# A change to a kernel

A Trainium2 kernel in Tile. Each change is traced through the code before it is run; then its result is given, and at the end why.

## The inputs

From the reference program:

~~~python
D_MODEL = 1024
BATCH = 1
SEQ = 256
DEPTH = 1
CHUNK = 64
Q_BLOCK = 128
ATT_WIDTH = D_MODEL // 2
ATT_HEAD_DIM = 64
ATT_HEADS = ATT_WIDTH // (2 * ATT_HEAD_DIM)
LRU_WIDTH = D_MODEL - ATT_WIDTH
LRU_BLOCKS = 8
LRU_BLOCK_DIM = LRU_WIDTH // LRU_BLOCKS
LRU_C = 8.0
CONV_WIDTH = 4
IN_COLS = 3 * ATT_WIDTH + 2 * LRU_WIDTH
N_EXPERTS = 32
TOP_K = 4
D_EXPERT = D_MODEL
SWIGLU_LIMIT = 7.0
SWIGLU_ALPHA = 1.702
EXPERT_BLOCK = 256
ALPHA = (2.0 * DEPTH) ** 0.25
BETA = (8.0 * DEPTH) ** -0.25
LN_EPS = 1e-5
SUBLN_EPS = 1e-5
kernel_name = "hybrid_diffattn_rglru_moe_deepnorm"
~~~

The reference program's inputs, by name, type and shape:

~~~text
x: float32 [1, 256, 1024]
ln0_g: float32 [1024]
ln0_b: float32 [1024]
w_in: float32 [1, 1024, 2560]
conv_w: float32 [1, 4, 512]
conv_b: float32 [1, 512]
w_rg_a: float32 [1, 8, 64, 64]
b_rg_a: float32 [1, 8, 64]
w_rg_x: float32 [1, 8, 64, 64]
b_rg_x: float32 [1, 8, 64]
lru_lambda: float32 [1, 512]
lam_q1: float32 [1, 64]
lam_k1: float32 [1, 64]
lam_q2: float32 [1, 64]
lam_k2: float32 [1, 64]
subln_g: float32 [1, 128]
w_out: float32 [1, 1024, 1024]
ln1_g: float32 [1, 1024]
ln1_b: float32 [1, 1024]
w_router: float32 [1, 1024, 32]
b_router: float32 [1, 32]
w_gu: float32 [1, 32, 1024, 2048]
b_gu: float32 [1, 32, 2048]
w_down: float32 [1, 32, 1024, 1024]
b_down: float32 [1, 32, 1024]
ln2_g: float32 [1, 1024]
ln2_b: float32 [1, 1024]
~~~

## The kernel

This version passes the check below. Parts that the changes do not touch are left out, as marked.

~~~python
import math
from contextlib import ExitStack
import concourse.bass as bass
import concourse.tile as tile
from concourse import mybir
from concourse._compat import with_exitstack
from concourse.masks import make_identity
F32 = mybir.dt.float32
F32R = mybir.dt.float32r
I32 = mybir.dt.int32
AF = mybir.ActivationFunctionType
OP = mybir.AluOpType
AX = mybir.AxisListType
ENG = mybir.EngineType
P = 128
D = 1024
T = 256
NT = T // P
KT = D // P
H = 4
NE = 32
CAP = 64
OCAP = 32
ALPHA = 2.0 ** 0.25
EPS = 1e-5
LAM_INIT = 0.8 - 0.6 * math.exp(-0.0)
BIG = 1e30
NW1 = 6
NW2 = 3
# ... lines 30 to 38 stand in the diff
@with_exitstack
def trunk(ctx, tc, x, ln0_g, ln0_b, w_in, conv_w, conv_b, w_rg_a, b_rg_a, w_rg_x, b_rg_x,
          lru_lambda, lam_q1, lam_k1, lam_q2, lam_k2, subln_g, w_out, ln1_g, ln1_b,
          w_router, b_router, w_gu, b_gu, w_down, b_down, ln2_g, ln2_b, out, dbg=None, nexp=NE):
    nc = tc.nc
    ctx.enter_context(tc.manual_schedule(engines={ENG.PE}))
    V, A, PE, G, SP = nc.vector, nc.scalar, nc.tensor, nc.gpsimd, nc.sync
    PSUM = bass.MemoryType.PSUM
    def show(name, ap):
        if dbg and name in dbg:
            nc.gpsimd.dma_start(dbg[name], ap)
    keep = ctx.enter_context(tc.tile_pool(name="keep", bufs=1))
    wpool = ctx.enter_context(tc.tile_pool(name="wpool", bufs=NW1))
    sb, sa, sr = ExitStack(), ExitStack(), ExitStack()
    pb = sb.enter_context(tc.tile_pool(name="pb", bufs=1, side="right"))
    pr = sr.enter_context(tc.tile_pool(name="pr", bufs=1, side="right"))
    pa = sa.enter_context(tc.tile_pool(name="pa", bufs=1))
    s1p, s2p = ExitStack(), ExitStack()
    psp = s1p.enter_context(tc.tile_pool(name="psp", bufs=4, space=PSUM, side="right"))
    pss = s2p.enter_context(tc.tile_pool(name="pss", bufs=2, space=PSUM))
    wpool2 = []
    def f32(ap):
        return ap.bitcast(F32)
    def ps1(name):
        return psp.tile([P, 512], F32, tag="ps", name=name)
    def ps2(name):
        return pss.tile([P, 2, 512], F32, tag="sc", name=name)
    acc = [keep.tile([P, D], F32, name=f"acc{t}") for t in range(NT)]
    def kunit(t, name, shape=(P, D)):
        return keep.tile(list(shape), F32, tag=f"K{t}", name=name)
    def unit(tag, name, shape=(P, 4, T), dtype=F32):
        return pa.tile(list(shape), dtype, tag=tag, name=name)
    def wtile(name, pool=0):
        return (wpool, *wpool2)[pool].tile([P, 4096], F32, tag=f"w{pool}", name=name)
    def load_in(c, parts):
        w = wtile(f"win{c}").rearrange("p (j n) -> p j n", j=KT)
        src = w_in[0][:, c * 512:(c + 1) * 512].rearrange("(j p) n -> p j n", p=P)
        n = KT // parts
        for i in range(parts):
            SP.dma_start(w[:, i * n:(i + 1) * n], src[:, i * n:(i + 1) * n])
        return w
    def load_out(c):
        w = wtile(f"wout{c}").rearrange("p (j n) -> p j n", j=4)
        SP.dma_start(w, w_out[0][c * 512:(c + 1) * 512, :].rearrange("(j p) n -> p j n", p=P))
# ... lines 83 to 94 stand in the diff
    xt = [kunit(t, f"x{t}") for t in range(NT)]
# ... lines 96 to 126 stand in the diff
    SP.dma_start(wr, w_router[0].rearrange("(j p) e -> p j e", p=P))
    br = pb.tile([1, NE], F32, name="br")
    SP.dma_start(br, b_router)
    bgu = keep.tile([P, 512], F32, name="bgu")
    for q in range(4):
        SP.dma_start(bgu[q * 32:(q + 1) * 32, :], b_gu[0][:, q * 512:(q + 1) * 512])
    g1b = pb.tile([P, D], F32, name="g1b")
    b1b = pb.tile([P, D], F32, name="b1b")
    bcast(g1b, ln1_g)
    bcast(b1b, ln1_b)
    wout[1] = load_out(1)
    nchunk = [0]
    W = {}
    def load_chunk():
        i = nchunk[0]
        nchunk[0] += 1
        e, c = divmod(i, 6)
        if e >= nexp:
            return
        r = i % (NW1 + NW2 + NW3)
        w = wtile(f"we{e}_{c}", 0 if r < NW1 else 1 if r < NW1 + NW2 else 2)
        if c < 4:
            v = w.rearrange("p (j n) -> p j n", j=2)
            s = w_gu[0, e][c * 256:(c + 1) * 256, :].rearrange("(j p) n -> p j n", p=P)
            SP.dma_start(v, s)
        else:
            v = w.rearrange("p (g j n) -> p g j n", g=2, j=2)
            s = w_down[0, e].rearrange("(g c j p) n -> p g c j n", g=2, c=2, p=P)[:, :, c - 4]
            if e == nexp - 1 and c == 5:
                for j in range(2):
                    for g in range(2):
                        SP.dma_start(v[:, g, j], s[:, g, j])
            else:
                for g in range(2):
                    SP.dma_start(v[:, g], s[:, g])
        W[e, c] = v
    for _ in range(NW1):
        load_chunk()
    ident = keep.tile([P, P], F32, name="ident")
    make_identity(nc, ident)
    warm = keep.tile([P, 1], F32, name="warm")
    eps_t = keep.tile([P, 1], F32, name="eps_t")
    V.memset(eps_t, EPS)
    zero_t = keep.tile([P, 1], F32, name="zero_t")
    V.memset(zero_t, 0.0)
# ... lines 172 to 178 stand in the diff
           allow_small_or_imprecise_dtypes=True)
    before = pb.tile([P, P], F32, name="before")
    G.memset(before, 1.0)
    G.affine_select(out=before, in_=before, pattern=[[1, P]], compare_op=OP.is_gt, fill=0.0,
                    base=0, channel_multiplier=-1)
    iota2 = keep.tile([P, 2, CAP], F32, name="iota2")
    G.iota(iota2, pattern=[[0, 2], [1, CAP]], base=0, channel_multiplier=0,
           allow_small_or_imprecise_dtypes=True)
    def ln_finish(st, name, pool):
        mv = pool.tile([P, 2], F32, tag="mv", bufs=2, name=f"mv_{name}")
        V.bn_aggr(mv, st)
        rs = pool.tile([P, 1], F32, tag="rs", bufs=2, name=f"rs_{name}")
        i = A.activation(rs, mv[:, 1:2], AF.Sqrt, bias=eps_t, scale=1.0)
        V.reciprocal(rs, rs)
        return mv, rs, i
    def split(hi, src, lo, eng=None, act=True):
        if act:
            A.activation(hi, src, AF.Copy)
        else:
            V.tensor_copy(hi, src)
        (eng or V).tensor_sub(lo, src, f32(hi))
    def small_transpose(dst, src, ps, rows):
# ... lines 201 to 207 stand in the diff
            hi, lo = [t.rearrange("p (j n) -> p j n", j=2) for t in pieces(f"{c}_{jp}")]
            split(hi, win[c][:, 2 * jp:2 * jp + 2], lo, G if jp in LOP[c] else V)
            halves[c, jp] = hi, lo
    def split_out(c):
        for j in range(4):
# ... lines 213 to 226 stand in the diff
        for h in range(2):
            V.bn_stats(st[:, h], xt[t][:, h * 512:(h + 1) * 512])
        mv, rs, _ = ln_finish(st, f"ln0_{t}", pa)
# ... lines 230 to 237 stand in the diff
                A.activation(tmp[:, j], pst[k2][:, j], AF.Identity, bias=gb[:, 1, k:k + 1], scale=gb[:, 0, k:k + 1])
            else:
# ... lines 240 to 246 stand in the diff
        return (hi[:, j, ms], xh[:, k]), (hi[:, j, ms], xo[:, k]), (lo[:, j, ms], xh[:, k])
    def proj(c, ps, ks, ms=(0, 1, 2, 3)):
        for k in ks:
            for m in ms:
                for i, (a, b) in enumerate(passes(c, k // 2, k % 2, k, m)):
                    PE.matmul(ps[m // 2][:, m % 2], a, b, start=k == 0 and m % 2 == 0 and i == 0,
# ... lines 253 to 339 stand in the diff
    for h in range(2):
# ... lines 341 to 361 stand in the diff
        sc = ps2(f"sc{h}")
        for qt in range(NT):
            for m in range(2):
                ms = slice(m * 64, (m + 1) * 64)
                PE.matmul(sc[:, m, qt * P:qt * 256 + P], qT[ms, h, qt * P:(qt + 1) * P],
                          kT[ms, h, :P * (qt + 1)], start=True, stop=True)
        s = pa.tile([P, 2, 384], F32, tag="s", bufs=SB, name=f"s{h}")
        sm[h] = s
        V.scalar_tensor_tensor(s, distm[:, None, :].to_broadcast([P, 2, 384]), -(2.0 ** (-8.0 * (h + 1) / H)),
                               sc[:, :, :384], op0=OP.mult, op1=OP.add)
        mx = pa.tile([P, 2, 2], F32, tag="mx", bufs=2, name=f"mx{h}")
        zs = pa.tile([P, 2, 2], F32, tag="zs", bufs=2, name=f"zs{h}")
        for qt in range(NT):
            V.tensor_reduce(mx[:, qt], s[:, :, cols[qt]], axis=AX.X, op=OP.max, negate=True)
        for qt in range(NT):
            for m in range(2):
                sm["exp"] = A.activation(s[:, m, cols[qt]], s[:, m, cols[qt]], AF.Exp, bias=mx[:, qt, m:m + 1],
                                         scale=1.0, accum_out=zs[:, qt, m:m + 1])
        V.reciprocal(zs, zs)
        V.tensor_scalar(zs[:, :, 1], zs[:, :, 1], lam, None, op0=OP.mult)
        for qt in range(NT):
# ... lines 383 to 439 stand in the diff
    cwb = pb.tile([P, 2, NE], F32, name="cwb")
    G.tensor_mul(wrg, wr, gb1[:, 0, :, None].to_broadcast([P, KT, NE]))
# ... lines 442 to 459 stand in the diff
    reco = unit("B", "reco", dtype=F32R)
    with tc.issue_after(msq.ins):
        for h in range(2):
            hs = slice(2 * h, 2 * h + 2)
            A.activation(gl[:, hs], gps[h], AF.Gelu_apprx_tanh)
            V.tensor_mul(rec[:, hs], rec[:, hs], gl[:, hs])
            split(rech[:, hs], rec[:, hs], reco[:, hs])
    show("rec", rec)
    split_out(1)
    ps = ps2("cw_ps")[:, 0]
    PE.matmul(ps[:, :2 * NE], ones, wsum, start=True, stop=False, skip_group_check=True)
    PE.matmul(ps[:, NE:2 * NE], ones[0:1, :], br, start=False, stop=True, skip_group_check=True)
    V.tensor_copy(cwb, ps[:, :2 * NE].rearrange("p (a b) -> p a b", a=2))
    mix = [[ps1(f"mix{t}_{n}") for n in range(2)] for t in range(NT)]
    def out_mm(t, n, h, o, hl, first, last):
        ts, ns = slice(t * P, (t + 1) * P), slice(n * 512, (n + 1) * 512)
        for i, (a, b) in enumerate(((h[:, ts], hl[0][:, ns]), (o[:, ts], hl[0][:, ns]), (h[:, ts], hl[1][:, ns]))):
            PE.matmul(mix[t][n], a, b, start=first and i == 0, stop=last and i == 2)
    for j in range(4):
# ... lines 479 to 508 stand in the diff
    L, m8, rem = [], [], []
    def top4(t, ps, mv, rs):
        nm, lb = small("nm", t, 1), small("lb", t, NE)
        l, m, gt, eq, cs, r = (small(n, t, w) for n, w in
                               (("L", NE), ("m8", 8), ("gt", NE), ("eq", NE), ("cs", NE), ("rem", 2)))
        L.append(l), m8.append(m), rem.append(r)
        V.tensor_scalar(nm, mv[:, 0:1], rs, -1.0, op0=OP.mult, op1=OP.mult)
        V.scalar_tensor_tensor(lb, cwb[:, 0], nm, cwb[:, 1], op0=OP.mult, op1=OP.add)
        V.scalar_tensor_tensor(l, ps, rs, lb, op0=OP.mult, op1=OP.add)
        show(f"logits{t}", l)
        V.max(m, l)
        V.tensor_scalar(gt, l, m[:, 3:4], None, op0=OP.is_gt)
        V.tensor_reduce(r[:, 0:1], gt, axis=AX.X, op=OP.add)
        V.tensor_scalar(r[:, 0:1], r[:, 0:1], -1.0, 4.0, op0=OP.mult, op1=OP.add)
        V.tensor_scalar(eq, l, m[:, 3:4], None, op0=OP.is_equal)
        V.tensor_tensor_scan(cs, ones[:, :NE], eq, 0.0, op0=OP.mult, op1=OP.add)
        V.scalar_tensor_tensor(eq, cs, r[:, 0:1], eq, op0=OP.is_le, op1=OP.mult)
        V.tensor_add(sel[:, t], gt, eq)
    def normal(t, mv, rs):
        V.tensor_scalar(n1[t], acc[t], mv[:, 0:1], rs, op0=OP.subtract, op1=OP.mult)
        G.tensor_mul(acc[t], n1[t], g1b)
        G.tensor_add(acc[t], acc[t], b1b)
        show(f"x1_{t}", acc[t])
    out_rec(0, 0)
    residual(0, 0)
    out_rec(0, 1)
    residual(0, 1)
    mv0, rs0, _ = ln_finish(st1[0], "ln1_0", pb)
    out_rec(1, 0)
# ... lines 538 to 551 stand in the diff
    normal(1, mv1, rs1)
    pos = [ps1(f"pos{t}")[:, :NE] for t in range(NT)]
    PE.matmul(pos[0], before, sel[:, 0], start=True, stop=True)
    PE.matmul(pos[1], ones, sel[:, 0], start=True, stop=False)
    PE.matmul(pos[1], before, sel[:, 1], start=False, stop=True)
    for t in range(NT):
        V.scalar_tensor_tensor(posm[:, t], pos[t], 1.0, sel[:, t], op0=OP.add, op1=OP.mult)
        V.tensor_scalar(posm[:, t], posm[:, t], -1.0, None, op0=OP.add)
    with tc.issue_after(sq1.ins):
        for t in range(NT):
            V.tensor_scalar(m8[t][:, 4:5], m8[t][:, 0:1], -1.0, None, op0=OP.mult)
            A.activation(L[t], L[t], AF.Exp, bias=m8[t][:, 4:5], scale=1.0)
            V.tensor_mul(L[t], L[t], sel[:, t])
            V.tensor_reduce(rem[t][:, 1:2], L[t], axis=AX.X, op=OP.add)
            V.reciprocal(rem[t][:, 1:2], rem[t][:, 1:2])
            V.tensor_scalar(gate[:, t], L[t], rem[t][:, 1:2], None, op0=OP.mult)
    ps = ps1("cnt_ps")
    for t in range(NT):
        PE.matmul(ps[0:1, :NE], ones[:, 0:1], sel[:, t], start=t == 0, stop=t == NT - 1)
    cnt = keep.tile([1, NE], I32, name="cnt")
    cpad = keep.tile([1, NE + 2], F32, name="cpad")
    cmax = keep.tile([1, NE + 1], I32, name="cmax")
    V.memset(cpad, 0.0)
    V.tensor_copy(cnt, ps[0:1, :NE])
    V.tensor_copy(cpad[:, 1:NE + 1], ps[0:1, :NE])
    V.tensor_tensor(cmax, cpad[:, 0:NE + 1], cpad[:, 1:NE + 2], op=OP.max)
    show("gate", gate)
    show("posm", posm)
    show("cnt", cnt)
    sa.close()
# ... lines 582 to 588 stand in the diff
    loop = ExitStack()
    wpool2.append(ctx.enter_context(tc.tile_pool(name="wpool3", bufs=NW3, reuse_waits="tile")))
# ... lines 591 to 599 stand in the diff
        n = len(es) * width
        S = wk.tile([P, NT, n], F32, tag=f"S{tag}", bufs=bufs, name=f"S{es[0]}")
        for t in range(NT):
            for i in range(len(es)):
                eng.tensor_scalar(S[:, t, i * width:(i + 1) * width], iota2[:, 0, 0:width], pm[:, t, i:i + 1],
                                  None, op0=OP.is_equal)
        xg = wk.tile([P, KT, n], F32, tag=f"xg{tag}", bufs=bufs, name=f"xg{es[0]}")
        return S, xg
    def gather_mm(S, xg, half):
        n = S.shape[-1]
        ps = mc("xg_ps")
        ks = range(half * 4, half * 4 + 4)
        for k in ks:
            for t in range(NT):
                PE.matmul(ps[:, (k % 4) * n:(k % 4 + 1) * n], n1[t][:, k * P:(k + 1) * P], S[:, t],
                          start=t == 0, stop=t == NT - 1)
        for k in ks:
            o, s = xg[:, k], ps[:, (k % 4) * n:(k % 4 + 1) * n]
            g, b = gb1[:, 0, k:k + 1], gb1[:, 1, k:k + 1]
            if half:
                V.tensor_scalar(o, s, g, b, op0=OP.mult, op1=OP.add)
            else:
                A.activation(o, s, AF.Identity, bias=b, scale=g)
# ... lines 623 to 653 stand in the diff
        ps = mc(f"actT_ps{e}")
        for c in range(2):
            PE.transpose(ps[:, c * P:(c + 1) * P], g[:, (2 * b + c) * P:(2 * b + c + 1) * P], ident)
        A.activation(at, ps[:, :2 * P].rearrange("p (c n) -> p c n", c=2), AF.Copy)
    def gtile(e):
        return wk.tile([P, 512], F32, tag="g", name=f"g{e}")
    def down_mm(e, at, w, tag, bufs):
        ng = P // w
        n = D // ng
        nb = KT // ng
        ps = pdn.tile([P, 512], F32, tag="dn", name=f"y{e}")
        for c in range(nb):
            for q in range(ng):
                k = q * nb + c
                for g in range(ng):
                    PE.matmul(ps[g * w:(g + 1) * w, :n], at[:, c, q * w:(q + 1) * w],
                              W[e, 4 + k % 4 // 2][:, k // 4, k % 2, g * n:(g + 1) * n],
                              start=c == 0 and q == 0, stop=c == nb - 1 and q == ng - 1, skip_group_check=True)
        y = wk.tile([P, n], F32, tag="y" + tag, bufs=bufs, name=f"ysb{e}")
        A.activation(y, ps[:, :n], AF.Copy)
        return y
    def gate_t(e, w, pm, eng, tag, bufs):
        sg = wk.tile([P, NT, P], F32, tag="sgate" + tag, bufs=bufs, name=f"sgate{e}")
        for t in range(NT):
            if w == CAP:
                eng.tensor_scalar(sg[:, t], iota2.rearrange("p a b -> p (a b)"), pm[:, t, 0:1],
                                  gate[:, t, e:e + 1], op0=OP.is_equal, op1=OP.mult)
            else:
                for g in range(P // w):
                    eng.tensor_scalar(sg[:, t, g * w:(g + 1) * w], iota2[:, 0, 0:w], pm[:, t, 0:1],
                                      gate[:, t, e:e + 1], op0=OP.is_equal, op1=OP.mult)
        ps = mc(f"gt_ps{e}")
        for t in range(NT):
            PE.transpose(ps[:, t * P:(t + 1) * P], sg[:, t], ident)
        gt = wk.tile([P, T], F32, tag="gtT" + tag, bufs=bufs, name=f"gtT{e}")
        A.activation(gt, ps[:, :T], AF.Copy)
        return gt
    def combine(e, w, y, gt):
        n = y.shape[-1]
        for t in range(NT):
            for g0 in range(0, P // w, 2):
                pp = [mc(f"cb{e}_{t}_{g0 + g}") for g in range(2)]
                for g in range(2):
                    gs = slice((g0 + g) * w, (g0 + g + 1) * w)
                    PE.matmul(pp[g][:, :n], gt[gs, t * P:(t + 1) * P], y[gs, :], start=True, stop=True)
                for g in range(2):
                    ns = slice((g0 + g) * n, (g0 + g + 1) * n)
                    V.tensor_add(acc[t][:, ns], acc[t][:, ns], pp[g][:, :n])
    def shifted(e, i):
        pm = wk.tile([P, NT, 1], F32, tag="pm", name=f"pm{e}_{i}")
        V.tensor_scalar(pm, posm[:, :, e:e + 1], -float(CAP + i * OCAP), None, op0=OP.add)
        return pm
    def more_up(e, i, aof):
        S, xg = gather([e], OCAP, shifted(e, i), V, "o", 1)
        for half in range(2):
            gather_mm(S, xg, half)
        g = gtile(e)
        swiglu(e, gu_mm(e, xg, 0, OCAP), 0, g)
# ... lines 712 to 715 left out
    def levels(cv, f, e, aof):
        with tc.If(cv > CAP, preferred_fallthrough_block=False):
# ... lines 718 to 741 left out
    def start_acc():
# ... lines 743 to 745 left out
        for t in range(NT):
# ... lines 747 to 749 left out
            for n in range(2):
                ns = slice(n * 512, (n + 1) * 512)
# ... lines 752 to 761 left out
        ps = gu_mm(e, xgs[gi][1], gj * CAP, CAP)
# ... lines 763 to 775 left out
        at = wk.tile([P, 4, P], F32, tag="actT", name=f"actT{e}")
# ... lines 777 to 783 left out
    fin = ctx.enter_context(tc.tile_pool(name="fin", bufs=1, side="right", reuse_waits="tile"))
# ... lines 785 to 788 left out
    of = out.rearrange("b (t p) d -> p (b t) d", p=P)
    for t in range(NT):
# ... lines 791 to 793 left out
        mv, rs, _ = ln_finish(st, f"ln2_{t}", fin)
        for n in range(2):
            ns = slice(n * 512, (n + 1) * 512)
# ... lines 797 to 804 left out
def kernel(**inputs):
# ... lines 806 to 812 left out
    for name in _INS:
        a = _np.ascontiguousarray(inputs[name])
        arrays[f"in_{name}_dram"] = a
        args.append(nc.dram_tensor(f"in_{name}_dram", a.shape, _mybir.dt.from_np(a.dtype), kind="ExternalInput").ap())
    for i, (shape, dtype) in enumerate(_OUTS):
        dt = _mybir.dt.from_np(_np.dtype(dtype))
        args.append(nc.dram_tensor(f"out_{i}_dram", shape, dt, kind="ExternalOutput").ap())
# ... lines 820 to 823 left out
~~~

## The check

Each version is built for the chip and then run in the instruction-level simulator with its race detector on. The run must end, and the outputs must be finite and agree with the reference within bounds. A version can fail by a data race, a semaphore race, a deadlock, NaN or inf, wrong values, a read of memory that it has not written, or a refusal by the build. The simulator fills memory that was never written with NaN and refuses most reads of bytes that still belong to an earlier tile. Tile gives a tile its slot at its first write; tiles of one tag take their slots in the order in which the code first writes them, while other ready work may be reordered; a deadlock over slots is found when the kernel is built.

## Change 1, to the kernel above

~~~diff
--- before.py
+++ after.py
@@ -30,9 +30,9 @@
 NW3 = 1
 EARLY = 3
 NOF = (T - CAP) // OCAP
-WARM = 8
-SB = 3
-LOP = ((1, 3), (1, 3), (1, 3), (0, 3), (1, 3), (1, 3), (1, 3))
+WARM = (8, 6, 3, 8)
+SB = 4
+LOP = ((0, 2, 3), (1, 3), (1, 3), (0, 1, 3), (0, 1, 2, 3), (0, 2), (1,))
 RING = 1024
 TKW = dict(schedule_with_timeline_sim=True)
 GROUPS = [[e, e + 1] for e in range(0, NE, 2)]
@@ -83,12 +83,16 @@
         return w
     def bcast(tile, row):
         SP.dma_start(tile, row.to_broadcast([P, D]))
-    rows_d = pa.tile([16, P], F32, name="rows_d")
+    tmps = [pa.tile([P, 2, T], F32, tag="s", bufs=SB, name=f"xn{k2}") for k2 in range(SB)]
+    distm = pa.tile([P, 384], F32, name="distm")
+    lamt = unit("U4", "lamt", (1, 6, 64))
+    lamr, lam2 = lamt[:, 0:4], lamt[:, 4:6]
+    wg = unit("W", "wg", (P, 2, 4, P))
+    xo = unit("xo", "xo", (P, KT, T), F32R)
+    rows_d = pa.tile([16, P], F32, tag="rows", name="rows_d")
     rows_c = pa.tile([32, P], F32, name="rows_c")
-    rows_1 = pa.tile([16, P], F32, name="rows_1")
+    rows_1 = pa.tile([16, P], F32, tag="rows", name="rows_1")
     row_s = pa.tile([1, P], F32, name="row_s")
-    lamt = unit("U2", "lamt", (1, 6, 64))
-    lamr, lam2 = lamt[:, 0:4], lamt[:, 4:6]
     for i, r in enumerate((ln0_g, ln0_b)):
         SP.dma_start(rows_d[8 * i:8 * i + 8, :], r.rearrange("(k c) -> k c", c=P))
     xf = x.rearrange("b (t p) d -> p (b t) d", p=P)
@@ -96,31 +100,30 @@
     for t in range(NT):
         SP.dma_start(xt[t], xf[:, t])
     win, wout = {}, {}
-    win[3] = load_in(3, 4)
+    win[0] = load_in(0, 4)
+    win[1] = load_in(1, 2)
+    for i, l in enumerate((lam_q1, lam_k1, lam_q2, lam_k2)):
+        SP.dma_start(lamr[:, i, :], l)
+    win[3] = load_in(3, 2)
     SP.dma_start(rows_c[0:16, :], conv_w[0].rearrange("w (b c) -> (w b) c", c=P))
     SP.dma_start(rows_c[16:20, :], conv_b.rearrange("o (b c) -> (o b) c", c=P))
     SP.dma_start(rows_c[20:24, :], b_rg_a[0].rearrange("(b two) d -> b (two d)", two=2))
     SP.dma_start(rows_c[24:28, :], b_rg_x[0].rearrange("(b two) d -> b (two d)", two=2))
     SP.dma_start(rows_c[28:32, :], lru_lambda.rearrange("o (b c) -> (o b) c", c=P))
-    win[0] = load_in(0, 2)
-    wg = unit("W", "wg", (P, 2, 4, P))
     G.memset(wg, 0.0)
     for i, w in enumerate((w_rg_a, w_rg_x)):
         s = w[0].rearrange("(b two) c d -> two c b d", two=2)
         for g in range(2):
             SP.dma_start(wg[g * 64:(g + 1) * 64, i, :, g * 64:(g + 1) * 64], s[g])
+    for i, r in enumerate((ln1_g, ln1_b)):
+        SP.dma_start(rows_1[8 * i:8 * i + 8, :], r[0].rearrange("(k c) -> k c", c=P))
+    SP.dma_start(row_s, subln_g)
+    win[2] = load_in(2, 2)
     lnb = []
     for r, n, tag in ((ln0_g, "g0b", "A"), (ln0_b, "b0b", "B")):
         b = unit(tag, n, (P, D))
         bcast(b, r[None, :])
         lnb.append(b)
-    win[1] = load_in(1, 2)
-    for i, l in enumerate((lam_q1, lam_k1, lam_q2, lam_k2)):
-        SP.dma_start(lamr[:, i, :], l)
-    for i, r in enumerate((ln1_g, ln1_b)):
-        SP.dma_start(rows_1[8 * i:8 * i + 8, :], r[0].rearrange("(k c) -> k c", c=P))
-    SP.dma_start(row_s, subln_g)
-    win[2] = load_in(2, 2)
     win[4] = load_in(4, 2)
     wout[0] = load_out(0)
     wr = pb.tile([P, KT, NE], F32, name="wr")
@@ -172,7 +175,6 @@
     A.activation(warm, eps_t, AF.Sqrt)
     ones = keep.tile([P, P], F32, name="ones")
     G.memset(ones, 1.0)
-    distm = pa.tile([P, 384], F32, name="distm")
     G.iota(distm[:, 0:128], pattern=[[-1, 128]], base=0, channel_multiplier=1,
            allow_small_or_imprecise_dtypes=True)
     G.iota(distm[:, 128:384], pattern=[[-1, 256]], base=128, channel_multiplier=1,
@@ -201,7 +203,7 @@
         PE.matmul(ps[:, :rows], src, ident[:rows, :rows], start=True, stop=True)
         V.tensor_copy(dst, ps[:, :rows])
     def pieces(name):
-        return [pr.tile([P, 1024], F32R, tag=tag, bufs=4, name=f"{tag}{name}") for tag in ("hi", "lo")]
+        return [pr.tile([P, 1024], F32R, tag=tag, bufs=n, name=f"{tag}{name}") for tag, n in (("hi", 4), ("lo", 3))]
     halves = {}
     def split_in(c):
         for jp in range(4):
@@ -213,14 +215,17 @@
             hi, lo = pieces(f"o{c}_{j}")
             split(hi, wout[c][:, j], lo, G if j in LOP[5 + c] else V)
             halves[5 + c, j] = hi, lo
-    for i in range(WARM):
-        PE.matmul(ps2(f"warm{i}")[:, 0, :P], ident, ident, start=True, stop=True)
+    wps = [ps2(f"warm{i}")[:, 0] for i in range(2)]
+    def busy(n):
+        for i in range(n):
+            PE.matmul(wps[0][:, :P], ident, ident, start=True, stop=True)
+    busy(WARM[0])
     gb = pa.tile([P, 2, KT], F32, name="gb")
-    small_transpose(gb.rearrange("p r k -> p (r k)"), rows_d, ps2("gb_ps")[:, 0], 16)
+    small_transpose(gb.rearrange("p r k -> p (r k)"), rows_d, wps[1], 16)
+    busy(WARM[1])
     hold = pr.tile([P, 1024], F32R, tag="hi", bufs=4, name="hold")
     V.memset(f32(hold[:, 0:1]), 0.0)
     xh = pr.tile([P, KT, T], F32R, tag="xh", name="xh")
-    xo = unit("xo", "xo", (P, KT, T), F32R)
     pst = [psp.tile([P, 2, T], F32, tag="ps", name=f"xT{k2}") for k2 in range(4)]
     for t in range(NT):
         st = pa.tile([P, 2, 6], F32, tag="st", bufs=2, name=f"st0_{t}")
@@ -230,8 +235,9 @@
         V.tensor_scalar(xt[t], xt[t], mv[:, 0:1], rs, op0=OP.subtract, op1=OP.mult)
         for k in range(KT):
             PE.transpose(pst[k // 2][:, k % 2, t * P:(t + 1) * P], xt[t][:, k * P:(k + 1) * P], ident)
+        busy(WARM[2 + t])
     for k2 in range(4):
-        tmp = pa.tile([P, 2, T], F32, tag="s", bufs=SB, name=f"xn{k2}")
+        tmp = tmps[k2] if k2 < SB else pa.tile([P, 2, T], F32, tag="s", bufs=SB, name=f"xn{k2}")
         for j in range(2):
             k = 2 * k2 + j
             if k2 % 2 == 0:
@@ -240,7 +246,7 @@
                 V.tensor_scalar(tmp[:, j], pst[k2][:, j], gb[:, 0, k:k + 1], gb[:, 1, k:k + 1],
                                 op0=OP.mult, op1=OP.add)
         sl = slice(2 * k2, 2 * k2 + 2)
-        split(xh[:, sl], tmp, xo[:, sl], G if k2 == 3 else V, act=k2 % 2 == 1)
+        split(xh[:, sl], tmp, xo[:, sl], act=k2 % 2 == 0)
     def passes(c, jp, j, k, m):
         hi, lo = halves[c, jp]
         ms = slice(m * P, (m + 1) * P)
@@ -253,87 +259,17 @@
                               stop=k == KT - 1 and i == 2, skip_group_check=True)
     def pj(c):
         return [psp.tile([P, 2, T], F32, tag="ps", name=f"pj{c}_{h}") for h in range(2)]
-    split_in(3)
-    xl = unit("U1", "xl", (P, 4, T + 3))
-    V.memset(xl[:, :, 0:3], 0.0)
-    ps = pj(3)
-    proj(3, ps, range(KT))
-    for h in range(2):
-        A.activation(xl[:, 2 * h:2 * h + 2, 3:], ps[h], AF.Copy)
-    pc = pa.tile([P, 8, 4], F32, name="pc")
-    small_transpose(pc.rearrange("p r b -> p (r b)"), rows_c, ps2("pc_ps")[:, 0], 32)
     split_in(0)
-    for t in range(NT):
-        G.tensor_mul(acc[t], xt[t], lnb[0])
-        G.tensor_add(acc[t], acc[t], lnb[1])
-        show(f"xn{t}", acc[t])
-    xc = unit("U4", "xc")
-    for b in range(4):
-        V.tensor_scalar(xc[:, b], xl[:, b, 3:3 + T], pc[:, 3, b:b + 1], pc[:, 4, b:b + 1], op0=OP.mult, op1=OP.add)
-        for w in range(3):
-            V.scalar_tensor_tensor(xc[:, b], xl[:, b, w:w + T], pc[:, w, b:b + 1], xc[:, b],
-                                   op0=OP.mult, op1=OP.add)
-    show("xc", xc)
     qT = unit("U3", "qT")
     ps = pj(0)
     proj(0, ps, range(KT))
     for h in range(2):
         A.activation(qT[:, 2 * h:2 * h + 2], ps[h], AF.Copy, scale=0.125)
-    r_t = unit("A", "r_t")
-    i_t = unit("B", "i_t")
-    for which, dst, bi in ((0, r_t, 5), (1, i_t, 6)):
-        for h in range(2):
-            ps = psp.tile([P, 2, T], F32, tag="ps", name=f"gate{which}_{h}")
-            for m in range(2):
-                PE.matmul(ps[:, m], wg[:, which, 2 * h + m], xc[:, 2 * h + m], start=True, stop=True)
-            for m in range(2):
-                b = 2 * h + m
-                sig = A.activation(dst[:, b], ps[:, m], AF.Sigmoid, bias=pc[:, bi, b:b + 1])
-    csp = pa.tile([P, 4], F32, name="csp")
-    e1 = pa.tile([P, 4], F32, name="e1")
-    s1 = pa.tile([P, 4], F32, name="s1")
-    z1 = pa.tile([P, 4], F32, name="z1")
-    h1 = pa.tile([P, 4], F32, name="h1")
-    ncsp = pa.tile([P, 4], F32, name="ncsp")
-    lams = pa.tile([1, 2], F32, name="lams")
-    lam1 = pa.tile([1, 1], F32, name="lam1")
-    lam = pa.tile([P, 1], F32, name="lam")
-    V.scalar_tensor_tensor(e1, pc[:, 7], -1.0, pc[:, 7], op0=OP.mult, op1=OP.max)
-    V.tensor_mul(lam2, lamr[:, 0::2, :], lamr[:, 1::2, :])
-    V.tensor_reduce(lams, lam2, axis=AX.X, op=OP.add)
-    with tc.issue_after(sig.ins):
-        A.activation(e1, e1, AF.Exp, scale=-1.0)
-        A.activation(lams, lams, AF.Exp)
-    G.tensor_scalar(s1, e1, 2.0, None, op0=OP.add)
-    V.reciprocal(s1, s1)
-    G.tensor_mul(s1, s1, e1)
-    G.tensor_mul(z1, s1, s1)
-    G.memset(h1, 1.0 / 17)
-    for n in (15, 13, 11, 9, 7, 5, 3, 1):
-        G.tensor_mul(h1, h1, z1)
-        G.tensor_scalar(h1, h1, 1.0 / n, None, op0=OP.add)
-    G.tensor_mul(h1, h1, s1)
-    G.tensor_scalar(h1, h1, 2.0, None, op0=OP.mult)
-    G.tensor_scalar(csp, pc[:, 7], -1.0, 0.0, op0=OP.mult, op1=OP.max)
-    G.tensor_add(csp, csp, h1)
-    G.tensor_scalar(ncsp, csp, 8.0, None, op0=OP.mult)
-    G.tensor_scalar(csp, csp, -8.0, None, op0=OP.mult)
-    V.tensor_sub(lam1, lams[:, 0:1], lams[:, 1:2])
-    V.tensor_scalar(lam1, lam1, LAM_INIT, None, op0=OP.add)
-    V.scalar_tensor_tensor(distm, distm, -1.0, distm, op0=OP.mult, op1=OP.max)
-    G.memset(distm[0:64, 64:128], BIG)
-    G.memset(distm[0:64, 320:384], BIG)
-    th = kunit(0, "th", (P, 4, T))
-    a2 = kunit(1, "a2", (P, 4, T))
-    V.tensor_mul(i_t, i_t, xc)
-    with tc.issue_after(sig.ins):
-        for b in range(4):
-            A.activation(th[:, b], r_t[:, b], AF.Tanh, scale=ncsp[:, b:b + 1])
-        for b in range(4):
-            A.activation(r_t[:, b], r_t[:, b], AF.Exp, scale=csp[:, b:b + 1])
-    V.tensor_mul(a2, r_t, r_t)
-    V.scalar_tensor_tensor(th, a2, 1.0, th, op0=OP.add, op1=OP.mult)
     split_in(1)
+    for t in range(NT):
+        G.tensor_mul(acc[t], xt[t], lnb[0])
+        G.tensor_add(acc[t], acc[t], lnb[1])
+        show(f"xn{t}", acc[t])
     kT = unit("U1", "kT")
     ps = pj(1)
     proj(1, ps, range(KT))
@@ -341,21 +277,20 @@
         A.activation(kT[:, 2 * h:2 * h + 2], ps[h], AF.Copy)
     show("qT", qT)
     show("kT", kT)
+    lams = pa.tile([1, 2], F32, name="lams")
+    lam1 = pa.tile([1, 1], F32, name="lam1")
+    lam = pa.tile([P, 1], F32, name="lam")
+    V.tensor_mul(lam2, lamr[:, 0::2, :], lamr[:, 1::2, :])
+    V.tensor_reduce(lams, lam2, axis=AX.X, op=OP.add)
+    A.activation(lams, lams, AF.Exp)
+    V.tensor_sub(lam1, lams[:, 0:1], lams[:, 1:2])
+    V.tensor_scalar(lam1, lam1, LAM_INIT, None, op0=OP.add)
     ps = ps2("ps_lam")[:, 0]
     PE.matmul(ps[:, 0:1], ones[0:1, :], lam1, start=True, stop=True)
     V.tensor_copy(lam, ps[:, 0:1])
-    split_in(2)
-    v_sb = unit("U2", "v_sb", (P, NT, 512))
-    vps = [ps1(f"v{t}") for t in range(NT)]
-    def values(ks):
-        for k in ks:
-            hi, lo = halves[2, k // 2]
-            for t in range(NT):
-                ts = slice(t * P, (t + 1) * P)
-                for i, (a, b) in enumerate(((xh[:, k, ts], hi[:, k % 2]), (xo[:, k, ts], hi[:, k % 2]),
-                                            (xh[:, k, ts], lo[:, k % 2]))):
-                    PE.matmul(vps[t], a, b, start=k == 0 and i == 0, stop=k == KT - 1 and i == 2)
-    aT = unit("W", "aT", (P, H, 384))
+    V.scalar_tensor_tensor(distm, distm, -1.0, distm, op0=OP.mult, op1=OP.max)
+    G.memset(distm[0:64, 64:128], BIG)
+    G.memset(distm[0:64, 320:384], BIG)
     sm = {}
     cols = (slice(0, 128), slice(128, 384))
     def scores(h):
@@ -383,57 +318,134 @@
             V.tensor_scalar(s[:, 1, cols[qt]], s[:, 1, cols[qt]], zs[:, qt, 1:2], None, op0=OP.mult)
             V.scalar_tensor_tensor(s[:, 0, cols[qt]], s[:, 0, cols[qt]], zs[:, qt, 0:1], s[:, 1, cols[qt]],
                                    op0=OP.mult, op1=OP.subtract)
+    split_in(3)
+    xl = unit("U2", "xl", (P, 4, T + 3))
+    V.memset(xl[:, :, 0:3], 0.0)
+    xps = pj(3)
+    proj(3, xps, range(0, 1))
+    scores(0)
+    scores(1)
+    proj(3, xps, range(1, 3))
+    pc = pa.tile([P, 8, 4], F32, name="pc")
+    small_transpose(pc.rearrange("p r b -> p (r b)"), rows_c, ps1("pc_ps"), 32)
+    scores(2)
+    proj(3, xps, range(3, 5))
+    scores(3)
+    proj(3, xps, range(5, 8))
+    for h in range(2):
+        A.activation(xl[:, 2 * h:2 * h + 2, 3:], xps[h], AF.Copy)
+    split_in(2)
+    xc = unit("U4", "xc")
+    for b in range(4):
+        V.tensor_scalar(xc[:, b], xl[:, b, 3:3 + T], pc[:, 3, b:b + 1], pc[:, 4, b:b + 1], op0=OP.mult, op1=OP.add)
+        for w in range(3):
+            V.scalar_tensor_tensor(xc[:, b], xl[:, b, w:w + T], pc[:, w, b:b + 1], xc[:, b],
+                                   op0=OP.mult, op1=OP.add)
+    show("xc", xc)
+    csp = pa.tile([P, 4], F32, name="csp")
+    e1 = pa.tile([P, 4], F32, name="e1")
+    s1 = pa.tile([P, 4], F32, name="s1")
+    z1 = pa.tile([P, 4], F32, name="z1")
+    h1 = pa.tile([P, 4], F32, name="h1")
+    ncsp = pa.tile([P, 4], F32, name="ncsp")
+    V.scalar_tensor_tensor(e1, pc[:, 7], -1.0, pc[:, 7], op0=OP.mult, op1=OP.max)
+    A.activation(e1, e1, AF.Exp, scale=-1.0)
+    G.tensor_scalar(s1, e1, 2.0, None, op0=OP.add)
+    V.reciprocal(s1, s1)
+    G.tensor_mul(s1, s1, e1)
+    G.tensor_mul(z1, s1, s1)
+    G.memset(h1, 1.0 / 17)
+    for n in (15, 13, 11, 9, 7, 5, 3, 1):
+        G.tensor_mul(h1, h1, z1)
+        G.tensor_scalar(h1, h1, 1.0 / n, None, op0=OP.add)
+    G.tensor_mul(h1, h1, s1)
+    G.tensor_scalar(h1, h1, 2.0, None, op0=OP.mult)
+    G.tensor_scalar(csp, pc[:, 7], -1.0, 0.0, op0=OP.mult, op1=OP.max)
+    G.tensor_add(csp, csp, h1)
+    G.tensor_scalar(ncsp, csp, 8.0, None, op0=OP.mult)
+    G.tensor_scalar(csp, csp, -8.0, None, op0=OP.mult)
+    v_sb = unit("U2", "v_sb", (P, NT, 512))
+    vps = [ps1(f"v{t}") for t in range(NT)]
+    def values(ks):
+        for k in ks:
+            hi, lo = halves[2, k // 2]
+            for t in range(NT):
+                ts = slice(t * P, (t + 1) * P)
+                for i, (a, b) in enumerate(((xh[:, k, ts], hi[:, k % 2]), (xo[:, k, ts], hi[:, k % 2]),
+                                            (xh[:, k, ts], lo[:, k % 2]))):
+                    PE.matmul(vps[t], a, b, start=k == 0 and i == 0, stop=k == KT - 1 and i == 2)
+    aT = {}
     def weights_t(h):
+        if not aT:
+            aT[0] = unit("W", "aT", (P, H, 384))
         ps = ps1(f"aT{h}")
         for i in range(3):
             PE.transpose(ps[:, i * P:(i + 1) * P], sm[h][:, 0, i * P:(i + 1) * P], ident)
-        A.activation(aT[:, h], ps[:, :384], AF.Copy)
-    values((0, 1))
-    scores(0)
-    scores(1)
-    values((2, 3))
-    scores(2)
-    scores(3)
-    values((4, 5, 6, 7))
+        A.activation(aT[0][:, h], ps[:, :384], AF.Copy)
+    r_t = unit("A", "r_t")
+    i_t = unit("B", "i_t")
+    values((0, 1, 2))
+    for which, dst, bi in ((0, r_t, 5), (1, i_t, 6)):
+        for h in range(2):
+            ps = psp.tile([P, 2, T], F32, tag="ps", name=f"gate{which}_{h}")
+            for m in range(2):
+                PE.matmul(ps[:, m], wg[:, which, 2 * h + m], xc[:, 2 * h + m], start=True, stop=True)
+            for m in range(2):
+                b = 2 * h + m
+                with tc.issue_after(sm["exp"].ins):
+                    sig = A.activation(dst[:, b], ps[:, m], AF.Sigmoid, bias=pc[:, bi, b:b + 1])
+    values((3,))
+    weights_t(0)
+    weights_t(1)
+    values((4, 5))
+    weights_t(2)
+    weights_t(3)
+    values((6, 7))
     for t in range(NT):
         A.activation(v_sb[:, t], vps[t], AF.Copy)
-    with tc.issue_after(sm["exp"].ins):
+    split_in(4)
+    th = kunit(0, "th", (P, 4, T))
+    a2 = kunit(1, "a2", (P, 4, T))
+    V.tensor_mul(i_t, i_t, xc)
+    with tc.issue_after(sig.ins):
+        for b in range(4):
+            A.activation(th[:, b], r_t[:, b], AF.Tanh, scale=ncsp[:, b:b + 1])
+        for b in range(4):
+            aexp = A.activation(r_t[:, b], r_t[:, b], AF.Exp, scale=csp[:, b:b + 1])
+    V.tensor_mul(a2, r_t, r_t)
+    V.scalar_tensor_tensor(th, a2, 1.0, th, op0=OP.add, op1=OP.mult)
+    with tc.issue_after(aexp.ins):
         A.activation(th, th, AF.Sqrt)
     V.tensor_mul(th, th, i_t)
     rec = unit("U4", "rec")
     for b in range(4):
         V.tensor_tensor_scan(rec[:, b], r_t[:, b], th[:, b], 0.0, op0=OP.mult, op1=OP.add)
-    split_in(4)
     gps = pj(4)
     proj(4, gps, range(0, 2))
-    weights_t(0)
-    weights_t(1)
-    proj(4, gps, range(2, 3))
-    weights_t(2)
-    weights_t(3)
     gsub = pa.tile([P, 1], F32, name="gsub")
     gb1 = keep.tile([P, 2, KT], F32, name="gb1")
     ps = ps1("gb1_ps")
     small_transpose(gsub, row_s, ps, 1)
     V.tensor_scalar(gsub, gsub, 1.0 - LAM_INIT, None, op0=OP.mult)
-    small_transpose(gb1.rearrange("p r k -> p (r k)"), rows_1, ps, 16)
-    proj(4, gps, range(3, 4))
-    op = pss.tile([P, NT, H, P], F32, tag="sc", name="op")
+    small_transpose(gb1.rearrange("p r k -> p (r k)"), rows_1, ps1("gb1_ps"), 16)
     on = kunit(0, "on", (P, NT, H, P))
     ms = pa.tile([P, NT, H], F32, name="ms")
+    op = [ps2(f"op{qt}")[:, 0].rearrange("p (h c) -> p h c", h=H) for qt in range(NT)]
     for qt in range(NT):
         for h in range(H):
             for kt in range(qt + 1):
-                PE.matmul(op[:, qt, h], aT[:, h, (qt + kt) * P:(qt + kt + 1) * P], v_sb[:, kt, h * P:(h + 1) * P],
+                PE.matmul(op[qt][:, h], aT[0][:, h, (qt + kt) * P:(qt + kt + 1) * P], v_sb[:, kt, h * P:(h + 1) * P],
                           start=kt == 0, stop=kt == qt, skip_group_check=True)
-        for h in range(H):
-            A.activation(on[:, qt, h], op[:, qt, h], AF.Square, accum_out=ms[:, qt, h:h + 1])
-    msq = A.activation(ms, ms, AF.Sqrt, bias=eps_t, scale=1.0 / 128)
+    with tc.issue_after(aexp.ins):
+        for qt in range(NT):
+            for h in range(H):
+                A.activation(on[:, qt, h], op[qt][:, h], AF.Square, accum_out=ms[:, qt, h:h + 1])
+        msq = A.activation(ms, ms, AF.Sqrt, bias=eps_t, scale=1.0 / 128)
     V.reciprocal(ms, ms)
     for qt in range(NT):
         for h in range(H):
-            V.tensor_scalar(on[:, qt, h], op[:, qt, h], ms[:, qt, h:h + 1], None, op0=OP.mult)
-    proj(4, gps, range(4, 6))
+            V.tensor_scalar(on[:, qt, h], op[qt][:, h], ms[:, qt, h:h + 1], None, op0=OP.mult)
+    proj(4, gps, range(2, 6))
     wrg = pb.tile([P, KT, NE], F32, name="wrg")
     wrb = pb.tile([P, KT, NE], F32, name="wrb")
     wsum = pb.tile([P, 2, NE], F32, name="wsum")
@@ -442,18 +454,18 @@
     G.tensor_mul(wrb, wr, gb1[:, 1, :, None].to_broadcast([P, KT, NE]))
     V.tensor_reduce(wsum[:, 0], wrg.rearrange("p k e -> p e k"), axis=AX.X, op=OP.add)
     V.tensor_reduce(wsum[:, 1], wrb.rearrange("p k e -> p e k"), axis=AX.X, op=OP.add)
-    split_out(0)
-    proj(4, gps, range(6, 8), (0, 1))
-    atp = pss.tile([P, H, T], F32, tag="sc", name="atp")
     atth = unit("U1", "atth", dtype=F32R)
     atto = unit("U3", "atto", dtype=F32R)
     for hh in range(2):
-        for h in (2 * hh, 2 * hh + 1):
+        atp = ps2(f"atp{hh}")[:, 0].rearrange("p (h t) -> p h t", h=2)
+        for h in range(2):
             for qt in range(NT):
-                PE.transpose(atp[:, h, qt * P:(qt + 1) * P], on[:, qt, h], ident)
+                PE.transpose(atp[:, h, qt * P:(qt + 1) * P], on[:, qt, 2 * hh + h], ident)
         hs = slice(2 * hh, 2 * hh + 2)
-        A.activation(atth[:, hs], atp[:, hs], AF.Identity, bias=zero_t, scale=gsub)
-        V.scalar_tensor_tensor(atto[:, hs], atp[:, hs], gsub, f32(atth[:, hs]), op0=OP.mult, op1=OP.subtract)
+        A.activation(atth[:, hs], atp, AF.Identity, bias=zero_t, scale=gsub)
+        V.scalar_tensor_tensor(atto[:, hs], atp, gsub, f32(atth[:, hs]), op0=OP.mult, op1=OP.subtract)
+    split_out(0)
+    proj(4, gps, range(6, 8), (0, 1))
     proj(4, gps, range(6, 8), (2, 3))
     gl = kunit(1, "gl", (P, 4, T))
     rech = unit("A", "rech", dtype=F32R)
@@ -479,30 +491,42 @@
         for t in range(NT):
             for n in range(2):
                 out_mm(t, n, atth[:, j], atto[:, j], halves[5, j], j == 0, False)
-    def out_rec(t, n):
-        for j in range(4):
+    def out_rec(t, n, js=range(4)):
+        for j in js:
             out_mm(t, n, rech[:, j], reco[:, j], halves[6, j], False, j == 3)
+    pgu, begun = [], {}
+    def open_pgu():
+        pgu.append(ctx.enter_context(tc.tile_pool(name="pgu", bufs=4, space=PSUM, reuse_waits="tile")))
+    def begin_gu(e, w=CAP):
+        n = 2 * D * w // P
+        ps = [pgu[0].tile([P, 512], F32, tag="gu", name=f"h{e}_{b}") if w == CAP else
+              pdn.tile([P, 512], F32, tag="dn", name=f"h{e}") for b in range(n // 512)]
+        for b in range(n // 512):
+            for g in range(P // w):
+                q = (g * n + b * 512) // 512
+                PE.matmul(ps[b][g * w:(g + 1) * w], ident[:, 32 * q + e:32 * q + e + 1].to_broadcast([P, w]), bgu,
+                          start=True, stop=False, skip_group_check=True)
+        if w == CAP:
+            begun[e] = ps
+        return ps
     n1 = [kunit(t, f"n1_{t}") for t in range(NT)]
     rT = pr.tile([P, KT, T], F32, tag="xh", name="rT")
     sel = pb.tile([P, NT, NE], F32, name="sel")
     gate = keep.tile([P, NT, NE], F32, name="gate")
     posm = keep.tile([P, NT, NE], F32, name="posm")
     st1 = [pb.tile([P, 2, 6], F32, tag="st", bufs=2, name=f"st1_{t}") for t in range(NT)]
-    rps = {}
     def residual(t, n):
         ns = slice(n * 512, (n + 1) * 512)
         V.scalar_tensor_tensor(acc[t][:, ns], acc[t][:, ns], ALPHA, mix[t][n], op0=OP.mult, op1=OP.add)
         V.bn_stats(st1[t][:, n], acc[t][:, ns])
     def rows_t(t, n):
-        if t not in rps:
-            rps[t] = ps2(f"rT{t}")
+        ps = ps2(f"rT{t}_{n}")[:, 0] if t == 0 else ps1(f"rT{t}_{n}")
         for j in range(4):
             k = n * 4 + j
-            PE.transpose(rps[t][:, n, j * P:(j + 1) * P], acc[t][:, k * P:(k + 1) * P], ident)
-        A.activation(rT[:, n * 4:n * 4 + 4, t * P:(t + 1) * P],
-                     rps[t][:, n].rearrange("p (j n) -> p j n", j=4), AF.Copy)
-    def logits(t, ps):
-        for k in range(KT):
+            PE.transpose(ps[:, j * P:(j + 1) * P], acc[t][:, k * P:(k + 1) * P], ident)
+        A.activation(rT[:, n * 4:n * 4 + 4, t * P:(t + 1) * P], ps.rearrange("p (j n) -> p j n", j=4), AF.Copy)
+    def logits(t, ps, ks=range(KT)):
+        for k in ks:
             PE.matmul(ps, rT[:, k, t * P:(t + 1) * P], wrg[:, k], start=k == 0, stop=k == KT - 1)
     def small(tag, t, n):
         return pb.tile([P, n], F32, tag=tag, bufs=2, name=f"{tag}{t}")
@@ -538,14 +562,21 @@
     residual(1, 0)
     rows_t(0, 0)
     rows_t(0, 1)
-    out_rec(1, 1)
+    out_rec(1, 1, range(2))
+    lg = [ps1("lg0")[:, :NE]]
+    logits(0, lg[0])
+    out_rec(1, 1, range(2, 4))
     residual(1, 1)
     mv1, rs1, sq1 = ln_finish(st1[1], "ln1_1", pb)
-    lg = [ps1(f"lg{t}")[:, :NE] for t in range(NT)]
-    logits(0, lg[0])
     rows_t(1, 0)
+    s2p.close()
+    open_pgu()
+    begin_gu(0)
     rows_t(1, 1)
-    logits(1, lg[1])
+    lg.append(ps1("lg1")[:, :NE])
+    logits(1, lg[1], range(4))
+    logits(1, lg[1], range(4, 8))
+    begin_gu(1)
     top4(0, lg[0], mv0, rs0)
     top4(1, lg[1], mv1, rs1)
     normal(0, mv0, rs0)
@@ -582,7 +613,6 @@
     wpool2.append(ctx.enter_context(tc.tile_pool(name="wpool2", bufs=NW2, reuse_waits="tile")))
     for _ in range(NW2):
         load_chunk()
-    s2p.close()
     s1p.close()
     sr.close()
     sb.close()
@@ -591,9 +621,8 @@
     for _ in range(NW3):
         load_chunk()
     wk = loop.enter_context(tc.tile_pool(name="wk", bufs=2, side="right", reuse_waits="tile"))
-    pgu = loop.enter_context(tc.tile_pool(name="pgu", bufs=2, space=PSUM, reuse_waits="tile"))
-    pdn = loop.enter_context(tc.tile_pool(name="pdn", bufs=1, space=PSUM, reuse_waits="tile"))
-    pmc = loop.enter_context(tc.tile_pool(name="pmc", bufs=3, space=PSUM, reuse_waits="tile"))
+    pdn = loop.enter_context(tc.tile_pool(name="pdn", bufs=1, space=PSUM, reuse_waits="tile", side="right"))
+    pmc = loop.enter_context(tc.tile_pool(name="pmc", bufs=3, space=PSUM, reuse_waits="tile", side="right"))
     def mc(name):
         return pmc.tile([P, 512], F32, tag="mc", name=name)
     def gather(es, width, pm, eng, tag, bufs):
@@ -623,31 +652,25 @@
     def gu_mm(e, xg, o, w):
         ng = P // w
         n = 2 * D // ng
-        ps = (pgu.tile([P, n], F32, tag="gu", name=f"h{e}") if w == CAP else
-              pdn.tile([P, n], F32, tag="dn", name=f"h{e}"))
-        for b in range(n // 512):
-            for g in range(ng):
-                q = (g * n + b * 512) // 512
-                PE.matmul(ps[g * w:(g + 1) * w, b * 512:(b + 1) * 512],
-                          ident[:, 32 * q + e:32 * q + e + 1].to_broadcast([P, w]), bgu,
-                          start=True, stop=False, skip_group_check=True)
+        ps = begun.pop(e) if e in begun and w == CAP else begin_gu(e, w)
+        begun.pop(e, None)
         nb = n // 512
         order = [(k, b) for k in range(KT - 2) for b in range(nb)]
         order += [(k, b) for b in range(nb) for k in range(KT - 2, KT)]
         for k, b in order:
             for g in range(ng):
                 c0 = g * n + b * 512
-                PE.matmul(ps[g * w:(g + 1) * w, b * 512:(b + 1) * 512], xg[:, k, o:o + w],
+                PE.matmul(ps[b][g * w:(g + 1) * w], xg[:, k, o:o + w],
                           W[e, k // 2][:, k % 2, c0:c0 + 512],
                           start=False, stop=k == KT - 1, skip_group_check=True)
-        return ps[:, :n]
+        return ps
     def swiglu(e, ps, b, g):
         ns = slice(b * 256, (b + 1) * 256)
         l = wk.tile([P, 256], F32, tag="l", name=f"l{e}")
         s = wk.tile([P, 256], F32, tag="sg", name=f"sg{e}")
-        V.tensor_scalar(g[:, ns], ps[:, b * 512:(b + 1) * 512:2], 7.0, None, op0=OP.min)
+        V.tensor_scalar(g[:, ns], ps[b][:, 0::2], 7.0, None, op0=OP.min)
         A.activation(s, g[:, ns], AF.Sigmoid, scale=1.702)
-        V.tensor_scalar(l, ps[:, b * 512 + 1:(b + 1) * 512:2], 7.0, -7.0, op0=OP.min, op1=OP.max)
+        V.tensor_scalar(l, ps[b][:, 1::2], 7.0, -7.0, op0=OP.min, op1=OP.max)
         V.scalar_tensor_tensor(l, l, 1.0, g[:, ns], op0=OP.add, op1=OP.mult)
         V.tensor_mul(g[:, ns], l, s)
     def act_t(e, g, b, at):
~~~

### Trace

1. Hunks in order.
- Constants: `WARM` becomes a tuple, `SB` goes 3 to 4, and `LOP` moves some `lo` subtractions between engines.
- Loads: `tmps`, `distm`, `lamt`, `wg` and `xo` are declared early. `rows_d` and `rows_1` share tag `rows`. `lamt` moves to `U4`. The DMA order changes.
- `pieces`: tag `hi` keeps 4 slots, tag `lo` gets 3.
- Warm-up: `wps` holds two `sc` tiles, and `busy` adds matmuls into `wps[0]`.
- Projections are reordered to 0, 1, 3, 2, 4. Scores run inside projection 3, and gates and `aT` inside the values. `xl` moves to `U2`.
- `op` and `atp` become `ps2` tiles that use one bank each. `split_out(0)` moves later.
- Tail: `out_rec` takes `js`. `begin_gu` and `open_pgu` are new. `rows_t(1, …)` uses `ps1`.
- Pools: `pgu` opens early with 4 one-bank slots, and `pdn` and `pmc` go to the right side. `gu_mm` and `swiglu` index a list of banks.

2. `WARM` indices: `busy(WARM[2 + t])` runs with t=0 and 1, so it reads entries 2 and 3 of four. `tmps[k2] if k2 < SB` covers k2=0..3. Tag `s` then serves xn0..xn3 followed by s0..s3 on 4 slots, and each xn is last read by its `split`. Nothing loops back here.

3. Tag `rows`, default one slot: can the SP queue stall for ever? The `rows_1` DMA must wait until `rows_d` has been read by `small_transpose(gb…, rows_d, wps[1], 16)`. On PE, only `busy(8)` on `ident` stands before that read. `ident` comes from `make_identity`, which needs no load queued behind `rows_1`. The wait ends.

4. `U4` is lamt, xc, rec. lamt's last reader is `V.tensor_reduce(lams, lam2, …)`, before xc. `U2` is xl, v_sb, and xl is last read by the convolution. `W` is wg, aT. aT's first write follows `weights_t(0)`, and the gate matmuls that read wg stand earlier on PE. `distm` is filled by the iotas, made absolute and masked before `scores(0)`. Those tags close in program order.

5. Tag `ps`, 4 slots: xT0..3, then pj0, pj1 and pj3 in pairs. `pc_ps` is a third beside `xps`. Then v0 and v1 hold two slots while the four gate tiles and aT0..3 rotate through the other two. The gates are freed by sigmoids ordered after `sm["exp"]`. That exp depends on scores already earlier on PE, so no cycle forms.

6. Tag `sc`, 2 slots of two banks: `op0` and `op1`, then the `atp` tiles. `op[qt][:, h]` finishes each h before the next h starts. The start clears only written-bits and the finished data stays, as the Trainium skill's PSUM page states. Shapes are 4×128 and 2×256 columns, each 512.

7. Tag `lo` goes from 4 to 3: does every consumer free a tile before the fourth is needed? Start with the inputs. For c=0 the first writes are lo0_0, lo0_1, lo0_2, then lo0_3, which must wait for lo0_0. `proj(0, ps, range(KT))` reads `halves[c, k // 2]`, so k=0 and 1 are the only readers of lo0_0. PE can pass those with only the first pair ready. It then proceeds to k=2, and lo0_3 gets its slot long before k=6. Projection 3, cut at k=1, 3 and 5, is the same with scores between. The matmuls of the scores read only qT and kT, produced before. Values on c=2 also go up in k.

8. For c=4, `proj(4, gps, range(6, 8), (0, 1))` and then `(2, 3)` read only jp=3 twice. Three `lo` tiles suffice there.

9. `split_out(0)`: the loop `for j in range(4)` is outermost around `out_mm(t, n, atth[:, j], atto[:, j], halves[5, j], …)`. All four (t, n) uses of `halves[5, 0]` come before any use of `halves[5, 1]`. lo o0_0 is free after j=0, so lo o0_3 can be written before j=3. This one closes too.

10. `split_out(1)` has the opposite nesting. `out_rec(t, n)` runs `for j in js` inside a single (t, n), and the calls are `out_rec(0, 0)`, `out_rec(0, 1)`, `out_rec(1, 0)`, `out_rec(1, 1, range(2))`, `out_rec(1, 1, range(2, 4))`. Each passes `halves[6, j]`, and `out_mm` reads both parts: its third pass is `(h[:, ts], hl[1][:, ns])`, where `hl[1]` is the `lo` tile.
- Last reader of lo o1_0: `out_rec(1, 1, range(2))`, j=0.
- Last reader of lo o1_1: the same call, j=1.
- Last reader of lo o1_2: `out_rec(1, 1, range(2, 4))`, j=2.
- First reader of lo o1_3: `out_rec(0, 0)`, j=3, third pass.

11. Run it with three slots. Once the o0 tiles drain, lo o1_0, o1_1 and o1_2 take all three. The write of lo o1_3, by V because `LOP[6]` is `(1,)`, needs one of them freed, the earliest by `out_rec(1, 1, range(2))`. PE is fixed in program order by `tc.manual_schedule(engines={ENG.PE})`, so PE meets `out_rec(0, 0)` j=3 first, and that matmul waits for lo o1_3. PE waits for V's write, and V's write waits for a slot that only later PE matmuls release.

12. Could something break the cycle? `hi` keeps 4, so the four `hi` tiles fit and do not matter. The PE order cannot move `out_rec(1, 1)` forward. Tiles of a tag are first written in code order, so no later `lo` tile exists to change it. `split_out`, `out_rec` and `out_mm` are all printed. The cycle stands on every schedule.

13. Could the build refuse for space earlier? `s` gains one slot of 2·384·4 = 3072 bytes per partition. `lo` loses 1024·4 = 4096, and sharing `rows` saves 512. The SBUF sum does not grow at these places. PSUM is 4 banks of psp plus 4 of pss, later 4 of pgu, then 1+3 on the right: eight throughout.

14. Remaining tail: `lg0` takes the slot of mix00, freed by `residual(0, 0)`. The rT1 tiles take those of mix01 and mix10, and `lg1` finds a free one at the latest after `residual(1, 1)`, whose matmuls precede. `begin_gu(0)` and `begin_gu(1)` each take two of the four `gu` slots and read `ident` and `bgu`, both written earlier. No second fault shows there.

15. Weighing: the `lo` tag needs four tiles live through the recurrent output projection and has three slots. The circular wait is certain, it is a slot deadlock found when the kernel is built, and it comes before any value could be compared. The forecast is a deadlock.

Verdict before the run: it deadlocks (chance of passing: 3 in 100).

### Result

The version deadlocked.

~~~text
DeadlockException: Deadlock detected!
Tile we0_5_164 (needed by I-165, InstDMACopy from kernel.py::164) is waiting for a slot of tag 'w0' of pool 'wpool' (bufs=6); all of that tag's slots are held by we0_0_153, we0_1_155, we0_2_157, we0_3_159, we0_4_161, wout1_151.
Tile loo1_3_1137 (needed by I-1139, InstTensorTensor from kernel.py::201) is waiting for a slot of tag 'lo' of pool 'pr' (bufs=3); all of that tag's slots are held by loo1_0_1125, loo1_1_1129, loo1_2_1133.
If the tiles on a line above must be live at the same time, raise bufs= for their tag or give some of them another tag.
  line 843, in kernel: with _tile.TileContext(nc, **TKW) as tc:
~~~

## Trying a fix

Step 11 found it: `loo1_3_1137`, written by I-1139, waits while `loo1_0_1125`, `loo1_1_1129` and `loo1_2_1133` hold all 3 `lo` slots. The stalled `wout1_151` in turn blocks `we0_5_164`. Only the fourth live piece needs a home; `U2`, dead after `v_sb`, supplies it.

~~~diff
--- before.py
+++ after.py
@@ -203,6 +203,9 @@
         PE.matmul(ps[:, :rows], src, ident[:rows, :rows], start=True, stop=True)
         V.tensor_copy(dst, ps[:, :rows])
-    def pieces(name):
-        return [pr.tile([P, 1024], F32R, tag=tag, bufs=n, name=f"{tag}{name}") for tag, n in (("hi", 4), ("lo", 3))]
+    def pieces(name, spare=False):
+        hi = pr.tile([P, 1024], F32R, tag="hi", bufs=4, name=f"hi{name}")
+        if spare:
+            return hi, unit("U2", f"lo{name}", (P, 1024), F32R)
+        return hi, pr.tile([P, 1024], F32R, tag="lo", bufs=3, name=f"lo{name}")
     halves = {}
     def split_in(c):
@@ -213,5 +216,5 @@
     def split_out(c):
         for j in range(4):
-            hi, lo = pieces(f"o{c}_{j}")
+            hi, lo = pieces(f"o{c}_{j}", c == 1 and j == 3)
             split(hi, wout[c][:, j], lo, G if j in LOP[5 + c] else V)
             halves[5 + c, j] = hi, lo
~~~

The last `lo` piece waits only for the `op` matmuls that read `v_sb`, all earlier on PE. It takes 4096 bytes inside `U2`, which `xl` already sizes at 4144, so no space is added, where a fourth `lo` slot would cost 4096. `sa` closes after its readers. The remaining risk is a hidden second fault in the new PSUM tail or the reordered projections. Chance of passing: 86 in 100.

The patched version passed the check.

The run confirms that the slot cycle is gone and that no second fault stops the check; the patched version was not run on a chip. The patch cures the fault, keeping three `lo` slots and `SB = 4`. In exchange, the fourth piece now waits for the matmuls that read `v_sb`. Tag `xo`, last read in projection 4, would be another place; no run tested it.

## Why change 1 failed

A tag needs as many slots as it has tiles that must be live at once before the fixed PE order reaches the first release. The rule comes from the code and the slot behaviour stated with the check. Before the change, the same nesting in `out_rec`, one whole pass over j for each `(t, n)`, was protected by `bufs=4` for both tags.

On a chip. The build stops while the instructions are being ordered, so no program exists and nothing reaches a chip.

The trace in hindsight. Steps 10 to 12 decided it, and the message confirms them. The recounts of step 13 agree: 2·384·4 = 3072 bytes more for `s`, 1024·4 = 4096 less for `lo`, 512 less for `rows`, and eight PSUM banks. The trace did not foresee the `w0` line, which follows from the same wait, since the blocked subtraction also reads `wout1`. It named no second fault, and the patched version's run shows none. The slots held in the message fit the claims of steps 7 to 9 for the earlier `lo` tiles: all of them had been released. The message by itself does not test the values or step 14; the patched version passes with the slot counts of step 13 and the tail of step 14 unchanged.

To carry over. When a tag's `bufs` is cut and its tiles are read on an engine with fixed order, check each tile after the first `bufs`: of the tiles written before it, all but `bufs - 1` must have their last reader on that engine before its own first reader there. A consumer that sweeps the whole group repeatedly on an engine with fixed order keeps every tile live, even where other consumers of that tag release them one by one.
